# A change to a kernel

A Trainium2 kernel in raw Bass. Each change is traced through the code before it is run; then its result is given, and at the end why.

## The inputs

From the reference program:

~~~python
D_MODEL = 1024
BATCH = 1
SEQ = 512
DEPTH = 1
DEC_BATCH = 8
DEC_SEQ = 1
PAST_LEN = 2048
PAGE_SIZE = 128
MIX_WIDTH = D_MODEL
HEAD_DIM = 64
ATTN_WIDTH = MIX_WIDTH // 2
N_Q_HEADS = ATTN_WIDTH // HEAD_DIM
N_KV_HEADS = 2
GQA_GROUP = N_Q_HEADS // N_KV_HEADS
KV_WIDTH = N_KV_HEADS * HEAD_DIM
WINDOW = 128
GM_WIDTH = MIX_WIDTH - ATTN_WIDTH
GM_GROUPS = 4
GM_DIM = GM_WIDTH // GM_GROUPS
CHUNK = 128
D_FF = 2816
PLE_DIM = 256
IN_COLS = ATTN_WIDTH + 2 * KV_WIDTH + 2 * GM_WIDTH
SPLITS = (ATTN_WIDTH, ATTN_WIDTH + KV_WIDTH, ATTN_WIDTH + 2 * KV_WIDTH,
          ATTN_WIDTH + 2 * KV_WIDTH + GM_WIDTH)
RMS_EPS = 1e-6
LN_EPS = 1e-5
ATTN_SCALE = HEAD_DIM ** -0.5
kernel_name = "hymba_swa_sink_gmlp_macaron_step"
_drawn_inputs = setup_inputs
def setup_inputs(seed: int = 0) -> dict:
    key = jax.random.key(seed)
    ks = iter(jax.random.split(key, 40))
    f32 = jnp.float32
    L, D, F = DEPTH, D_MODEL, D_FF
    def nrm(shape, scale):
        return jax.random.normal(next(ks), shape, f32) * scale
    def gain(shape):
        return 1.0 + nrm(shape, 0.05)
    return {
        "x_prompt": nrm((BATCH, SEQ, D), 1.0),
        "x_sample": nrm((DEC_BATCH, DEC_SEQ, D), 1.0),
        "cache_k_win": nrm((L, DEC_BATCH, WINDOW, N_KV_HEADS, HEAD_DIM), 1.0),
        "cache_v_win": nrm((L, DEC_BATCH, WINDOW, N_KV_HEADS, HEAD_DIM), 1.0),
        "p_prompt": nrm((L, BATCH, SEQ, PLE_DIM), 1.0),
        "p_sample": nrm((L, DEC_BATCH, DEC_SEQ, PLE_DIM), 1.0),
        "g_ffn1": gain((L, D)),
        "w1_ffn1": nrm((L, D, F), D ** -0.5),
        "w3_ffn1": nrm((L, D, F), D ** -0.5),
        "w2_ffn1": nrm((L, F, D), F ** -0.5),
        "g_mix": gain((L, D)),
        "w_in": nrm((L, D, IN_COLS), D ** -0.5),
        "b_in": nrm((L, IN_COLS), 0.02),
        "attn_sinks": nrm((L, N_Q_HEADS), 0.5),
        "gm_ln_g": gain((L, GM_WIDTH)),
        "gm_ln_b": nrm((L, GM_WIDTH), 0.02),
        "gm_w_s": nrm((L, GM_GROUPS, CHUNK, CHUNK), CHUNK ** -0.5),
        "gm_b_s": 1.0 + nrm((L, GM_GROUPS, CHUNK), 0.1),
        "w_out": nrm((L, MIX_WIDTH, D), MIX_WIDTH ** -0.5),
        "b_out": nrm((L, D), 0.02),
        "g_ffn2": gain((L, D)),
        "w1_ffn2": nrm((L, D, F), D ** -0.5),
        "w3_ffn2": nrm((L, D, F), D ** -0.5),
        "w2_ffn2": nrm((L, F, D), F ** -0.5),
        "g_ple": gain((L, D)),
        "w_ple_gate": nrm((L, D, D), D ** -0.5),
        "w_ple_proj": nrm((L, PLE_DIM, D), PLE_DIM ** -0.5),
        "g_final": gain((D,)),
    }
def setup_inputs(seed=0):
    import zlib
    import numpy as np
    out = dict(_drawn_inputs(seed))
    spreads = {}
    factors = {'attn_sinks': 8.0, 'gm_ln_b': 2.855, 'b_out': 3.337, 'g_ffn2': 3.458, 'g_ple': 169.957}
    for name, (base, spread) in spreads.items():
        noise = np.random.default_rng([zlib.crc32(name.encode()), seed]).standard_normal(out[name].shape)
        drawn = base * np.exp(spread * noise) if base else spread * noise
        out[name] = __import__('jax').numpy.asarray(drawn.astype(out[name].dtype))
    for name, factor in factors.items():
        out[name] = (out[name] * factor).astype(out[name].dtype)
    return out
~~~

## The kernel

This version passes the check below. Parts that the changes do not touch are left out, as marked.

~~~python
import collections
from contextlib import ExitStack
import concourse.bass as bass
from concourse import mybir
F32 = mybir.dt.float32
F32R = mybir.dt.float32r
I32 = mybir.dt.int32
ALU = mybir.AluOpType
ACT = mybir.ActivationFunctionType
AX_X = mybir.AxisListType.X
P = 128
D, FF, PLE = 1024, 2816, 256
TP, TS = 512, 8
T = TP + TS
HALF = T // 2
NB = TP // P
KD, KF, KP = D // P, FF // P, PLE // P
HD, NQ, NKV, GQ = 64, 8, 2, 4
GM, GG = 512, 4
W = 128
# ... lines 21 to 33 left out
ITEM_UNIT = (3, 4, 5, 6, 7, 8, 9, 10)
C_BOUT, C_Q, C_K, C_V, C_U, C_G, C_FIN, C_LNG, C_LNB, N_COLS = 32, 40, 44, 45, 46, 50, 54, 62, 66, 70
# ... lines 36 to 43 stand in the diff
X_DIRECT = (0, 1, 4, 5, 6, 7)
X_BY_DVE = (2, 3)
# ... lines 46 to 51 left out
CHUNKS = ((0, 1), (9, 10))
DN_CHUNKS = ((2, 3, 4, 5), (6, 7, 8))
H_SLOT = (2, 3, 0, 1, 2, 3, 0, 1, 2, 3, 0)
UNITS = ()
for pair_ in range(2, KF // 2):
    UNITS += (("up", pair_, 0),)
    for chunk_, pairs_ in enumerate(DN_CHUNKS):
        if pair_ == pairs_[-1] + 1:
            UNITS += tuple(("dn", chunk_, i) for i in range(KD // 2))
    UNITS += (("up", pair_, 1),)
# ... lines 62 to 68 stand in the diff
UNIT_STEPS = ("w_sum13", "w_hi_a", "w_sum24", "w_hi_13", "w_lo_a", "w_hi_24", "w_lo_13", "w_hi_22", "w_lo_24",
              "w_lo_22")
def ffn_loads():
# ... lines 72 to 84 stand in the diff
        if kind == "up":
            return [("w", "up", n) for n in arg[0]]
        return [("w", "down", arg[0], m) for m in arg[1]]
# ... lines 88 to 98 left out
    at = {}
    def put(n, place, *what):
# ... lines 101 to 108 stand in the diff
        put(n + 1, "d", ("h", p))
        if p not in DN_PAIRS:
            put(n + 1, "e", ("h_hi", p), ("h_lo", p))
        else:
            put(n + 1, "e", ("h_hi", p), ("h_sum", p), ("hs_hi", p))
            if any(p == pairs[-1] for pairs in DN_CHUNKS):
                put(n + 1, "f", ("h_lo", p), ("hs_lo", p))
            else:
                put(n + 2, "b", ("h_lo", p))
                put(n + 2, "c", ("hs_lo", p))
    def finish(n):
        kind, p, i = UNITS[n]
        if kind == "dn":
# ... lines 122 to 128 stand in the diff
                steps += side[n]
        elif kind == "unit":
            n, = arg
# ... lines 132 to 137 stand in the diff
            steps.append(("prod", n, 1))
            if behind:
                steps.append(("comb", n - 1))
            steps += at.get((n, "a"), []) + q[0]
            steps += [("prod", n, 5), ("seed", n)] + q[1] + at.get((n, "b"), [])
            if behind:
                steps.append(("prod", n - 1, 4))
            steps += [("snap", n, 5)] + q[2] + at.get((n, "c"), []) + [("prod", n, 6)]
            if behind:
                steps += finish(n - 1)
            steps += at.get((n, "d"), []) + q[3] + [("prod", n, 2), ("snap", n, 6)] + at.get((n, "e"), []) + q[4]
            if is_dn:
                steps.append(("dn_b", n))
            steps.append(("prod", n, 3))
# ... lines 152 to 157 stand in the diff
            q = [ahead[a:b] for a, b in zip([0] + cut, cut)]
# ... lines 159 to 177 stand in the diff
        return [("in", u) for u in range(N_IN)]
    return [("gate", 0), ("proj", 0), ("proj", 1)] + [("gate", m) for m in range(1, KD)]
def weight_plan(steps):
    done, count = {}, 0
    for s in range(2):
        for kind, *arg in steps:
# ... lines 184 to 195 left out
        for key in (last_keys(0) + [("out", m) for m in range(KD)] if s == 0 else last_keys(1)):
            count += 1
            done[key] = count
    used, arrived = [0] * 14, collections.Counter()
    cell, slot, free, raw, index = {}, {}, {}, {}, {}
    def tile(key, s_, parts=1):
        c = SLOT_CELL[s_]
        slot[key], cell[key] = s_, c
        free[key] = max(used[c], used[c + 1])
        used[c] = used[c + 1] = done[key]
        arrived[s_] += 16 * parts
        raw[key] = arrived[s_]
        index[key] = len(index)
    for s in range(2):
        half = s
        for kind, *arg in ffn_loads():
            if kind == "unit":
# ... lines 213 to 215 left out
                b = 7 * half
                cell[key], slot[key] = b, half
                for r, (name, *_) in PRODUCT.items():
                    free[(name, s, j)] = used[b + CELL[name]]
                    used[b + CELL[name]] = done[("prod", s, j, r)]
                for name, lane, parts in (("a11", 3 * half, 1), ("a12", 6 + half, 1),
# ... lines 222 to 227 stand in the diff
                    order = (1, 2, 0) if s == 1 and kind == "up" and arg[0][0] == 0 else (0, 1, 2)
                    tile(key, 3 * half + order[r])
            half = 1 - half
        if s == 0:
            n = 0
            for key in last_keys(0) + [("out", m) for m in range(KD)]:
# ... lines 234 to 240 left out
def mixer_steps():
# ... lines 242 to 272 left out
    def put(u, k, *stages):
        extra[(u, k)] = list(stages) + extra.get((u, k), [])
# ... lines 275 to 288 left out
    steps = []
# ... lines 290 to 299 left out
def hybrid_decoder_layer(nc, a, o):
    steps = mixer_steps()
    ffn = ffn_steps()
    done, cell, slot, free, raw, index = weight_plan(ffn)
    with ExitStack() as ctx:
        def sb(name, shape, dt=F32, scope=ctx):
            return scope.enter_context(nc.sbuf_tensor(name, shape, dt))
        def skip(scope, nbytes, name):
            sb(name, [P, nbytes // 4], scope=scope)
        def sem(name):
            return ctx.enter_context(nc.semaphore(name))
# ... lines 311 to 332 left out
        with ExitStack() as s:
            wh = sb("w_hi", [P, 14, 512], F32R, s)
            with ExitStack() as under:
                w_raw = sb("w_raw", [P, 14, 512], scope=under)
            wl = sb("w_lo", [P, 14, 512], F32R, s)
# ... lines 338 to 342 left out
            with ExitStack() as under:
                skip(under, 4 * Q * 4, "skip_t4")
                h_hi = sb("h_hi", [P, KD, T], F32R, under)
                h_lo = sb("h_lo", [P, KD, T], F32R, under)
            hop_hi = sb("hop_hi", [P, 4, 7, Q], F32R, s)
            with ExitStack() as under:
                hop = sb("hop", [P, 4, 7, Q], scope=under)
            hop_lo = sb("hop_lo", [P, 4, 7, Q], F32R, s)
# ... lines 351 to 419 left out
        raw_in = [sem(f"raw_in{i}") for i in range(10)]
        w_hi_ready, w_lo_ready = sem("w_hi_ready"), sem("w_lo_ready")
        unit_done = sem("unit_done")
# ... lines 423 to 434 left out
        sq_added = sem("sq_added")
        stat_summed, root_ready = sem("stat_summed"), sem("root_ready")
        stat_spread, rstd_ready = sem("stat_spread"), sem("rstd_ready")
# ... lines 438 to 443 stand in the diff
        seeded, snapped, combined = sem("seeded"), sem("snapped"), sem("combined")
        kept_added, x_added = sem("kept_added"), sem("x_added")
        w_negated, down_lo, out_lo = sem("w_negated"), sem("down_lo"), sem("out_lo")
        lo_in = [sem(f"lo_in{i}") for i in range(2)]
        xn_made, xo_summed = sem("xn_made"), sem("xo_summed")
        xo_hi_ready, xo_lo_ready = sem("xo_hi_ready"), sem("xo_lo_ready")
        mix_in = sem("mix_in")
        cache_in, ws_in = sem("cache_in"), sem("ws_in")
# ... lines 452 to 487 left out
        def pair(i, width=HALF):
            return ps[:, 2 * i:2 * i + 2, 0:width]
# ... lines 490 to 492 left out
            return ap.rearrange("p (h t) -> p h t", h=2)
        def col(c):
# ... lines 495 to 501 stand in the diff
        def w_cells(t, s, n, name, count=1):
            c = cell[("unit", s, n)] + CELL[name]
            return t[:, c:c + count, 0:k_tiles(n) * P]
        def w_second(s, n, i):
            width = k_tiles(n) * P
            return w_a2[:, (N_UNIT * s + n) % 2, i * width:(i + 1) * width].unsqueeze(1)
        def w_part(s, n, k_half, m):
# ... lines 509 to 512 left out
            k0, k1 = 2 * DN_CHUNKS[p][0], 2 * DN_CHUNKS[p][-1] + 2
# ... lines 514 to 519 left out
        def slot_read(s, p):
            before = [q for q in range(p) if H_SLOT[q] == H_SLOT[p]]
            if not before:
                return done[("up", s, N_STD - 1)]
            if before[-1] in CHUNKS[0]:
                return done[("down", s, 0, KD - 1)]
            c = next(c for c in range(len(DN_CHUNKS)) if before[-1] in DN_CHUNKS[c])
            return done[("prod", s, UNIT_OF[("dn", c, KD // 2 - 1)], 4)]
        def h_rows(p):
            return (2, T4 + 1, T4 - B22) if p in DN_PAIRS else (2, 4, 1)
        t4 = tt[:, 0:2, :].rearrange("p a (h t) -> p (a h) t", h=2)
        def flat(ap):
            return ap.rearrange("p a t -> p (a t)")
        def banks(first, step):
            return ps[:, first:first + step + 1:step, 0:HALF]
# ... lines 535 to 550 stand in the diff
            elif key in down_index:
                eng.wait_ge(down_lo, down_index[key] + 1)
            elif key in first_out:
                eng.wait_ge(out_lo, first_out.index(key) + 1)
            elif key in first_up:
                eng.wait_ge(up_lo, first_up.index(key) + 1)
            elif key in late_gates:
                eng.wait_ge(gate_lo, late_gates.index(key) + 1)
            else:
                i = summed.index(key)
                eng.wait_ge(lo_in[i % 2], 16 * (i // 2 + 1))
        def std_key(s, arg):
            kind, *rest = arg
            if kind == "next":
                return last_keys(s)[rest[0]]
            return (kind, s, *rest)
        w_dram = {n: a[n][0].rearrange("(k p) c -> p k c", p=P)
# ... lines 568 to 570 left out
        down_names = ("w2_ffn1", "w2_ffn2")
# ... lines 572 to 575 left out
        def _(sp_):
            def slot_free(key):
                if free[key]:
                    sp_.wait_ge(unit_done, free[key])
            def load(key, src):
                slot_free(key)
                kn = src.shape[1]
                dst = w_at(w_raw, key).rearrange("p (k c) -> p k c", k=kn)
                sp_.dma_start(dst, src).then_inc(raw_in[slot[key]], 16)
            def load_unit(s, n):
# ... lines 586 to 590 left out
                if UNITS[n][0] == "up":
                    _, p, i = UNITS[n]
                    c0 = (2 * p + 1) * P
                    sp_.dma_start(w_a2[:, g % 2, :].rearrange("p (k c) -> p k c", k=KD),
                                  w_dram[up_names[s][i]][:, :, c0:c0 + P]).then_inc(raw_in[8 + g % 2], 16)
                else:
                    for r in range(2):
                        sp_.dma_start(w_second(s, n, r).rearrange("p o (k c) -> p (o k) c", k=kn), w_part(s, n, r, 1)
                                      ).then_inc(raw_in[8 + g % 2], 16)
                for r, name in enumerate(("a11", "a12")):
                    slot_free((name, s, n))
                    lane = 6 + slot[("unit", s, n)] if r else 3 * slot[("unit", s, n)]
                    sp_.dma_start(w_cells(w_raw, s, n, name).rearrange("p o (k c) -> p (o k) c", k=kn),
                                  w_part(s, n, r, 0)).then_inc(raw_in[lane], 16)
            def load_ffn(s, first=0):
                for kind, *arg in ffn_loads():
                    if kind == "unit":
                        load_unit(s, arg[0])
                    elif kind == "up":
# ... lines 610 to 615 stand in the diff
                        for m in ms:
                            load(("down", s, c, m), w_dram[down_names[s]][:, k0:k1, m * P:(m + 1) * P])
            for h, landed in enumerate((x_in, x_in_right)):
                for b in range(NB):
                    part = slice(h * 512, (h + 1) * 512)
                    sp_.dma_start(x_rows[:, b, part], a["x_prompt"][0, b * P:(b + 1) * P, part]).then_inc(landed[b], 16)
# ... lines 622 to 625 left out
            for name in ("g_mix", "g_ffn2", "g_ple", "b_out"):
                sp_.dma_start(rows[r0:r0 + 8, :], a[name][0].rearrange("(k p) -> k p", p=P)).then_inc(rows_in, 16)
# ... lines 628 to 638 left out
            for u, name in enumerate(IN_ORDER):
                key = ("in", u)
                c0 = offset[name[0]] + (int(name[1]) * P if name[0] in "ug" else 0)
                if name[0] == "q":
                    j = int(name[1])
                    slot_free(key)
                    for c in range(NKV):
                        src = w_dram["w_in"][:, :, c * 256 + j * HD:c * 256 + (j + 1) * HD]
                        dst = w_at(w_raw, key).rearrange("p (k c d) -> p k c d", k=KD, c=NKV)[:, :, c, :]
# ... lines 648 to 651 left out
            for m in range(KD):
                key = ("out", m)
                slot_free(key)
                dst = w_at(w_raw, key).rearrange("p (k c) -> p k c", k=KD)
# ... lines 656 to 673 left out
            for b in (2, 3):
                sp_.wait_ge(y_ready[b], 2)
                sp_.dma_start(o["y_prompt"][0, b * P:(b + 1) * P, :], y[:, b, :]).then_inc(out_done, 16)
            sp_.wait_ge(y_ready[NB], 2)
            sp_.dma_start(o["y_sample"].rearrange("b t d -> (b t) d"), y[0:TS, NB, :]).then_inc(out_done, 16)
            sp_.wait_ge(y_ready[0], 2)
            sp_.dma_start(o["y_prompt"][0, 0:P, :], y[:, 0, :]).then_inc(out_done, 16)
            sp_.wait_ge(out_done, 16 * 13)
        @block.scalar
        def _(act):
            def split_hi(key):
                act.wait_ge(raw_in[slot[key]], raw[key])
                nc.scalar.activation(w_at(wh, key), w_at(w_raw, key), ACT.Copy).then_inc(w_hi_ready, 1)
                if key in summed:
                    act.wait_ge(w_hi_ready, index[key] + 1)
# ... lines 689 to 698 stand in the diff
                nc.scalar.activation(rstd[:, 0:TP], ps[:, 6, :], ACT.Copy).then_inc(rstd_ready, 1)
# ... lines 700 to 707 stand in the diff
                            pass
                        else:
                            act.wait_ge(h_ready, 13 * s + f)
                        act.wait_ge(a_ready, 4 * s + f + 1)
                        nc.scalar.activation(tb, ta, ACT.Silu).then_inc(silu_ready, 1)
                    elif kind == "up" and arg[0] == 1:
                        spread(2 * s)
                    elif kind == "xo_hi":
# ... lines 716 to 719 left out
                        else:
                            act.wait_ge(xo_summed, 4 * s + 1 + (T1, T3, T2, T4).index(op))
                        nc.scalar.activation(xo_at(xo_hi, op), xo_at(xo_raw, op),
                                             ACT.Copy).then_inc(xo_hi_ready, 1)
                    elif kind == "w_hi_a":
                        j, = arg
                        half = slot[("unit", s, j)]
# ... lines 727 to 755 left out
                    elif kind == "snap":
# ... lines 757 to 759 left out
                        act.wait_ge(unit_done, done[("prod", s, j, r)])
                        if g:
                            act.wait_ge(combined, g)
                        nc.scalar.activation(snap[:, 0 if r == 5 else 1, :], ps[:, b + 2 if r == 5 else b, 0:Q], ACT.Copy,
                                             scale=1.0 if UNITS[j][0] == "up" else 0.5).then_inc(snapped, 1)
                    elif kind == "silu":
# ... lines 766 to 769 left out
                        act.wait_ge(combined, g + 1)
                        nc.scalar.activation(t4[:, 2:4, :], t4[:, 2:4, :], ACT.Silu)
                        act.wait_ge(unit_done, done[("prod", s, j, 4)])
                        act.wait_ge(h_ready, 13 * s + 4 + p - 2)
# ... lines 774 to 780 stand in the diff
                                             ACT.Copy).then_inc(h_hi_ready, 1)
                    elif kind == "hs_hi":
                        p, = arg
                        act.wait_ge(h_summed, 3 * (len(DN_PAIRS) * s + p - 1))
                        act.wait_ge(unit_done, slot_read(s, p))
                        nc.scalar.activation(flat(hop_hi[:, H_SLOT[p], 3:7, :]), flat(hop[:, H_SLOT[p], 3:7, :]),
                                             ACT.Copy).then_inc(hs_hi_ready, 1)
                    elif kind == "x_add" and arg[0]:
                        x_hi(2 * s + 1, arg[1])
                    elif kind == "p_split" and s:
                        act.wait_ge(p_ready, KP)
                        nc.scalar.activation(p_hi[:], p_t[:], ACT.Copy).then_inc(pple_hi, 1)
# ... lines 793 to 853 left out
            for kind, *arg in steps:
# ... lines 855 to 870 left out
                elif kind == "evac":
# ... lines 872 to 882 left out
                    else:
                        dst = {"q": q_t[:, j, :], "k": k_t[:], "v": v_t[:]}[name[0]]
# ... lines 885 to 1004 left out
        def _(pool):
            def split_lo(key):
# ... lines 1007 to 1018 left out
                pool.wait_ge(w_hi_ready, index[key] + 1)
                nc.gpsimd.tensor_tensor(w_at(wl, key), w_at(w_raw, key), w_at(wh, key).bitcast(F32),
                                        ALU.subtract).then_inc(w_lo_ready, 1)
            def clear_ssq(stat):
                if stat > 1:
                    pool.wait_ge(stat_summed, stat - 1)
                nc.gpsimd.memset(ssq[:], 0.0).then_inc(sq_added, 1)
            def add_square(stat, m):
                pool.wait_ge(sq_added, 9 * stat - 8)
                pool.wait_ge(sq_made, 8 * stat + m - 7)
# ... lines 1029 to 1035 stand in the diff
                        g = N_UNIT * s + j
                        pool.wait_ge(a22_negated, g + 1)
                        if g > 1:
                            pool.wait_ge(lo22_in[g % 2], 16 * (g // 2))
                        pool.dma_start(w_cells(wl, s, j, "a22").rearrange("p o (k c) -> p (o k) c", k=k_tiles(j)),
                                       w_part(s, j, 1, 1), accum_op=ALU.add).then_inc(lo22_in[g % 2], 16)
                    elif kind == "x_add" and arg[0]:
                        if arg[1] == 0:
                            pool.wait_ge(combined, N_UNIT * (s + 1))
# ... lines 1045 to 1095 left out
        def _(dve):
# ... lines 1097 to 1127 left out
            def x_lo(stat, m):
                dve.wait_ge(xg_hi_ready, 8 * stat + m + 1)
                nc.vector.scalar_tensor_tensor(out=xg[stat][1][:, m, :], in0=x[:, m, :], scalar=col(8 * stat + m),
                                               in1=xg[stat][0][:, m, :].bitcast(F32),
                                               op0=ALU.mult, op1=ALU.subtract).then_inc(xg_lo_ready, 1)
            def take_turned(dst, p):
                nc.vector.tensor_copy(dst[:, 0:TP], ps[:, 2 * p, :])
                return nc.vector.tensor_copy(dst[:, TP:T], ps[:, 2 * p + 1, 0:TS])
            def ffn_stage(s):
# ... lines 1137 to 1147 stand in the diff
                        if f == 0:
                            dve.wait_ge(rstd_ready, 2 * (2 * s + 1))
                        else:
                            dve.wait_ge(silu_ready, 13 * s + f)
                        dve.wait_ge(unit_done, done[("up", s, 2 * f)])
                        nc.vector.tensor_tensor(halves(ta), pair(STD_PAIR[2 * f]), halves(rstd[:]),
                                                ALU.mult).then_inc(a_ready, 1)
                    elif kind == "swi_b":
# ... lines 1156 to 1159 left out
                        dve.wait_ge(unit_done, done[("up", s, 2 * f + 1)])
# ... lines 1161 to 1239 left out
                    elif kind == "comb":
# ... lines 1241 to 1245 left out
                        if kind_ == "up":
                            dve.wait_ge(snapped, 2 * g + 2)
                            if i == 0:
                                dve.wait_ge(h_ready, 13 * s + 4 + p - 2)
                                dst = t4[:, 2:4, :]
                            else:
                                dve.wait_ge(unit_done, slot_read(s, p))
                                dst = hop[:, H_SLOT[p], slice(*h_rows(p)), :]
# ... lines 1254 to 1269 left out
                    elif kind == "dn_a":
# ... lines 1271 to 1273 left out
                        dve.wait_ge(unit_done, done[("prod", s, j, 3)])
# ... lines 1275 to 1277 left out
                    elif kind == "dn_d":
# ... lines 1279 to 1281 left out
                        dve.wait_ge(unit_done, done[("prod", s, j, 4)])
                        nc.vector.scalar_tensor_tensor(out=x[:, m, 0:Q], in0=ps[:, 3 * (j % 2), 0:Q], scalar=0.5,
                                                       in1=x[:, m, 0:Q], op0=ALU.mult, op1=ALU.add).then_inc(x_added, 1)
                    elif kind == "h":
                        p, = arg
                        j = UNIT_OF[("up", p, 1)]
                        g = N_UNIT * s + j
# ... lines 1289 to 1296 stand in the diff
                    elif kind == "h_sum":
                        p, = arg
                        h = hop[:, H_SLOT[p]]
                        before = 3 * (len(DN_PAIRS) * s + p - 2)
                        dve.wait_ge(h_ready, 13 * s + 4 + p - 1)
                        nc.vector.tensor_tensor(h[:, T1:T3 + 1, :], h[:, T4:T4 + 1, :].broadcast_to([P, 2, Q]),
                                                h[:, B11:B22 + 1, :], ALU.subtract).then_inc(h_summed, 1)
                        dve.wait_ge(h_summed, before + 1)
                        nc.vector.tensor_tensor(h[:, T2, :], h[:, B22, :], h[:, T1, :], ALU.subtract).then_inc(h_summed, 1)
                        dve.wait_ge(h_summed, before + 2)
# ... lines 1307 to 1313 stand in the diff
                        nc.vector.tensor_tensor(flat(hop_lo[:, H_SLOT[p], 0:n, :]), flat(hop[:, H_SLOT[p], 0:n, :]),
                                                flat(hop_hi[:, H_SLOT[p], 0:n, :]).bitcast(F32),
                                                ALU.subtract).then_inc(h_lo_ready, 1)
                    elif kind == "hs_lo":
                        p, = arg
                        dve.wait_ge(hs_hi_ready, len(DN_PAIRS) * s + p - 1)
                        nc.vector.tensor_tensor(flat(hop_lo[:, H_SLOT[p], 3:7, :]), flat(hop[:, H_SLOT[p], 3:7, :]),
                                                flat(hop_hi[:, H_SLOT[p], 3:7, :]).bitcast(F32),
                                                ALU.subtract).then_inc(hs_lo_ready, 1)
                    elif kind == "x_add":
                        c, m = arg
                        dve.wait_ge(unit_done, done[("down", s, c, m)])
                        if c:
                            dve.wait_ge(x_added, N_ADDED * (s + 1))
# ... lines 1328 to 1340 stand in the diff
                dve.wait_ge(x_turned, m + 1)
                nc.vector.tensor_copy(x[:, m, 0:TP], ps[:, X_BANK[m], :]).then_inc(x_by_dve, 1)
            def first_x_lo(m):
# ... lines 1344 to 1348 left out
                nc.vector.scalar_tensor_tensor(out=h_lo[:, m, 0:TP], in0=src, scalar=col(m),
                                               in1=h_hi[:, m, 0:TP].bitcast(F32), op0=ALU.mult,
                                               op1=ALU.subtract).then_inc(xg_lo_ready, 1)
# ... lines 1352 to 1400 left out
            for kind, *arg in steps:
# ... lines 1402 to 1433 left out
                elif kind == "soft":
                    i = arg[0]
                    j, bp, c0 = i // 2, i % 2, 16 * (i % 2)
                    dst = probs[:, bp]
# ... lines 1438 to 1457 left out
                elif kind == "p_scale":
# ... lines 1459 to 1464 left out
                    for r in range(2):
                        for c in range(NKV):
                            item = probs[:, i % 2, c, r, 0:keys(i % 2, r)]
                            at = c0 + 12 + 2 * c + r
# ... lines 1469 to 1680 left out
        def _(pe):
# ... lines 1682 to 1700 left out
            def stat_sum(stat):
                pe.wait_ge(sq_added, 9 * stat)
                for b in range(NB):
                    turn(ps[:, 6, b * P:(b + 1) * P], ssq[:, b * P:(b + 1) * P])
                pe.transpose(ps[0:TS, 7, P:2 * P], ssq[:, TP:T], ident[:]).then_inc(stat_summed, 1)
            def stat_out(stat):
                pe.wait_ge(root_ready, stat + 1)
                for b in range(NB):
                    turn(ps[:, 6, b * P:(b + 1) * P], rs[:, b:b + 1].broadcast_to([P, P]))
                turn(ps[:, 7, 8:8 + TS], rs[0:TS, NB:NB + 1].broadcast_to([TS, P]), TS).then_inc(stat_spread, 1)
# ... lines 1711 to 1716 left out
            def product(s, n, r):
# ... lines 1718 to 1725 left out
                if n == 0:
                    pe.wait_ge(xo_lo_ready, 7 * s + XO_ORDER.index(op) + 1)
                if r == 1:
# ... lines 1729 to 1735 stand in the diff
                            pe.wait_ge(x_added, N_ADDED * s + KD + KD // 2 * p + i_ + 1)
                        elif i_:
                            pe.wait_ge(h_ready, 13 * s + 4 + p - 1)
                        else:
                            pe.wait_ge(silu_ready, 13 * s + 4 + p - 1)
                elif r == 5 and n >= 2:
                    pe.wait_ge(combined, N_UNIT * s + n - 1)
# ... lines 1743 to 1751 left out
                cc = cell[("unit", s, n)] + CELL[name]
                for k in range(kn):
                    if kind == "up":
                        hi = xo_hi[:, op, k, :]
                        lo = xo_t4_lo[:, k, :] if op == T4 else xo_lo[:, op, k, :]
                    else:
                        p = DN_CHUNKS[c][k]
                        hi, lo = hop_hi[:, H_SLOT[p], op, :], hop_lo[:, H_SLOT[p], op, :]
                        if i == 0 and op < T1:
                            pe.wait_ge(h_lo_ready, 11 * s + p + 1)
                        elif i == 0:
                            pe.wait_ge(hs_lo_ready, len(DN_PAIRS) * s + p - 1)
                    for t, (w, m_) in enumerate(((wh, hi), (wh, lo), (wl, hi))):
                        ins = pe.matmul(ps[:, b, 0:Q], w[:, cc, k * P:(k + 1) * P], m_,
                                        start=(first and k == 0 and t == 0), stop=(k == kn - 1 and t == 2),
# ... lines 1767 to 1773 stand in the diff
                    if c:
                        if m == 0:
                            pe.wait_ge(x_added, N_ADDED * (s + 1))
                        elif m == 1:
                            pe.wait_ge(silu_ready, 13 * s + 13)
                        elif m == 2:
                            pe.wait_ge(combined, g0 + N_UNIT)
                        else:
                            pe.wait_ge(x_ready, 16 * s + (1, 2, 3, 5, 6)[m - 3])
# ... lines 1783 to 1790 stand in the diff
                for k in {None: range(kn), 0: range(2), 1: range(2, kn)}[part]:
# ... lines 1792 to 1798 stand in the diff
                            ins = pe.matmul(ps[:, bank + step * h, 0:HALF], w[:, cc, k % 4 * P:(k % 4 + 1) * P],
                                            m_[:, H_SLOT[p], row, :], start=(k == 0 and n == 0),
                                            stop=(k == kn - 1 and n == 2))
                if part != 0:
                    ins.then_inc(unit_done, 1)
            def first_stat_out():
# ... lines 1805 to 1807 left out
            def ffn_stage(s, vectors=None):
                src = xg[2 * s]
                for kind, *arg in ffn:
                    if kind == "up":
                        n, = arg
                        ready, between = None, []
                        if n < 3:
                            if s:
                                pe.wait_ge(x_ready, 8 + 6 + n)
# ... lines 1817 to 1827 stand in the diff
                            pe.wait_ge(rstd_ready, 2 * (2 * s + 1))
                        elif n == 4:
                            pe.wait_ge(a_ready, 4 * s + 1)
                        elif n == 5:
                            pe.wait_ge(ab_ready, 4 * s + 1)
                        elif n == 6:
                            pe.wait_ge(a_ready, 4 * s + 2)
# ... lines 1835 to 1879 left out
            for kind, *arg in steps:
# ... lines 1881 to 1953 left out
                elif kind == "scores":
# ... lines 1955 to 1966 left out
                    for c in range(NKV):
                        part = slice(c * HD, (c + 1) * HD)
                        for r in range(2):
                            b = 2 * bp + r
                            k0 = max(b - 1, 0) * W
# ... lines 1972 to 2156 left out
~~~

## The check

Each version is built for the chip and then run in the instruction-level simulator with its race detector on. The run must end, and the outputs must be finite and agree with the reference within bounds. A version can fail by a data race, a semaphore race, a deadlock, NaN or inf, wrong values, a read of memory that it has not written, or a refusal by the build. The simulator fills memory that was never written with NaN and refuses most reads of bytes that still belong to an earlier tile.

## Change 1, to the kernel above

~~~diff
--- before.py
+++ after.py
@@ -36,8 +36,8 @@
 Q = HALF
 N_IN = 14
 SLOT_CELL = (1, 3, 5, 8, 10, 12)
-MIX_SLOTS = (3, 2, 0, 1)
-LAST_SLOTS = (5, 0, 1, 2, 3, 4)
+MIX_SLOTS = (3, 0, 2, 1)
+LAST_SLOTS = (3, 0, 1, 2, 5, 4)
 CELL = {"a22": 0, "a11": 1, "a12": 2, "s1": 3, "s3": 4, "s2": 5, "s4": 6}
 B21, B11, B22, T1, T3, T2, T4 = range(7)
 X_BANK = (2, 3, 4, 5, 6, 4, 5, 7)
@@ -62,7 +62,9 @@
 UNIT_OF = {unit_: n for n, unit_ in enumerate(UNITS)}
 DN_PAIRS = tuple(p for pairs_ in DN_CHUNKS for p in pairs_)
 GROUPS = ((0, 1), (2, 3, 4), (5, 6, 7))
-LAST_GROUPS = ((0, 1, 2), (3, 4, 5), (6, 7))
+LAST_LOADS = ((0, 1), (2, 3), (4, 5), (6,), (7,))
+LAST_CELL = (1, 5, 3, 0, 0)
+LAST_LOAD = (0, 0, 1, 1, 2, 2, 3, 4)
 N_STD = 8
 N_UNIT = len(UNITS)
 N_ADDED = KD + KD // 2 * len(DN_CHUNKS)
@@ -72,13 +74,11 @@
     loads = [("up", (0, 1, 2)), ("up", (3, 4, 5)), ("up", (6, 7)), ("unit", 0)]
     loads += [("down", 0, ms) for ms in GROUPS]
     loads += [("unit", n) for n in range(1, N_UNIT)]
-    return loads + [("down", 1, ms) for ms in LAST_GROUPS]
+    return loads + [("last",)]
 def ffn_steps():
     loads = ffn_loads()
     steps = []
     def prep(i):
-        if i >= len(loads):
-            return [("w", "next", r) for r in range(3)]
         kind, *arg = loads[i]
         if kind == "unit":
             return [(name, arg[0]) for name in UNIT_STEPS]
@@ -101,8 +101,9 @@
         at[(n, place)] = at.get((n, place), []) + list(what)
     put(0, "b", ("h_hi", 0), ("xo_lo", 6))
     put(0, "c", ("swi_b", 3))
-    put(0, "d", ("h_lo", 0), ("h_hi", 1))
-    put(0, "e", ("h_lo", 1))
+    put(0, "d", ("h_lo", 0))
+    put(0, "e", ("h_hi", 1))
+    put(0, "f", ("h_lo", 1))
     for n, (kind, p, i) in enumerate(UNITS):
         if kind == "dn" or i == 0 or n == N_UNIT - 1:
             continue
@@ -122,7 +123,7 @@
             return [("dn_d", n)]
         return [] if i else [("silu", n)]
     for l, (kind, *arg) in enumerate(loads):
-        ahead = prep(l + 1)
+        ahead = prep(l + 1) if kind != "last" and loads[l + 1][0] != "last" else []
         if kind == "up":
             for n in arg[0]:
                 steps.append(("up", n))
@@ -132,6 +133,9 @@
             is_dn = UNITS[n][0] == "dn"
             if loads[l + 1][0] == "unit":
                 q = [ahead[0:1], ahead[1:3], ahead[3:5], ahead[5:7], ahead[7:10]]
+            elif loads[l + 1][0] == "last":
+                q = [[], [("hi", "last", 0)], [("hi", "last", 1), ("lo", "last", 0)],
+                     [("hi", "last", 2), ("lo", "last", 1)], [("lo", "last", 2)]]
             else:
                 q = [[], ahead[0:1], ahead[1:2], ahead[2:3], []]
             behind = loads[l - 1][0] == "unit"
@@ -152,6 +156,17 @@
             if is_dn:
                 steps.append(("dn_a", n))
             steps += at.get((n, "f"), []) + [("prod", n, 7)]
+        elif kind == "last":
+            n, p = N_UNIT - 1, KF // 2 - 1
+            steps += [("down_a", 0), ("comb", n), ("h_right",), ("h_right_hi",), ("h_right_lo",), ("prod", n, 4)]
+            steps += [("down_a", 1), ("h", p), ("h_hi", p), ("down_a", 2), ("h_lo", p)]
+            between = {2: [("hi", "last", 3)], 3: [("lo", "last", 3), ("hi", "last", 4)], 4: [("lo", "last", 4)],
+                       5: [("lo", "next", 0)]}
+            behind = {4: [("hi", "next", 0), ("p_turn", 0)], 5: [("hi", "next", 1), ("p_turn", 1)],
+                      6: [("lo", "next", 1), ("p_split",), ("hi", "next", 2)], 7: [("p_split_lo",), ("lo", "next", 2)]}
+            for m in range(KD):
+                steps += [("down_b" if m < 3 else "down", *(() if m < 3 else (1,)), m), ("x_add", 1, m)]
+                steps += between.get(m, []) + [("x_lo", m)] + behind.get(m, [])
         else:
             c, ms = arg
             cut = [len(ahead) * (r + 1) // len(ms) for r in range(len(ms))]
@@ -159,19 +174,9 @@
             if c == 0 and ms[0] == 0:
                 steps += [("down", 0, 0), ("comb", 0), ("prod", 0, 4)] + q[0] + [("silu", 0), ("x_add", 0, 0)]
                 steps += [("down", 0, 1)] + q[1] + [("x_add", 0, 1)]
-            elif ms[0] == 0:
-                n, p = N_UNIT - 1, KF // 2 - 1
-                steps += [("down_a", 0), ("comb", n)] + ahead[:1] + [("prod", n, 4), ("down_a", 1)]
-                steps += [("h", p), ("h_hi", p), ("down_a", 2), ("h_lo", p)] + ahead[1:]
-                for m in ms:
-                    steps += [("down_b", m), ("x_add", 1, m)]
             else:
                 for r, m in enumerate(ms):
                     steps += [("down", c, m)] + q[r] + [("x_add", c, m)]
-                    if c == 1 and m in (4, 5):
-                        steps.append(("p_turn", m - 4))
-                    elif c == 1 and m == 6:
-                        steps.append(("p_split",))
     return steps
 def last_keys(s):
     if s == 0:
@@ -222,6 +227,18 @@
                                           ("a2", 8 + g % 2, 2 if UNITS[j][0] == "dn" else 1)):
                     arrived[lane] += 16 * parts
                     raw[(name, s, j)] = arrived[lane]
+            elif kind == "last":
+                for j, ms in enumerate(LAST_LOADS):
+                    key = ("last", s, j)
+                    there = half if j < 4 else 1 - half
+                    c = 7 * there + LAST_CELL[j]
+                    lane = SLOT_CELL.index(c) if c in SLOT_CELL else 6 + there
+                    slot[key], cell[key] = lane, c
+                    free[key] = max(used[c:c + len(ms)])
+                    used[c:c + len(ms)] = [done[("down", s, 1, ms[-1])]] * len(ms)
+                    arrived[lane] += 16 * len(ms)
+                    raw[key] = arrived[lane]
+                    index[key] = len(index)
             else:
                 for r, t in enumerate(arg[-1]):
                     key = ("up", s, t) if kind == "up" else ("down", s, arg[0], t)
@@ -438,6 +455,7 @@
         dve_step = sem("dve_step")
         a_ready, silu_ready, ab_ready = sem("a_ready"), sem("silu_ready"), sem("ab_ready")
         h_ready, h_hi_ready, h_lo_ready = sem("h_ready"), sem("h_hi_ready"), sem("h_lo_ready")
+        h_right_made, h_right_hi, h_right_lo = sem("h_right_made"), sem("h_right_hi"), sem("h_right_lo")
         h_summed, hs_hi_ready, hs_lo_ready = sem("h_summed"), sem("hs_hi_ready"), sem("hs_lo_ready")
         w_summed, unit_hi, unit_lo = sem("w_summed"), sem("unit_hi"), sem("unit_lo")
         a22_negated, lo22_in = sem("a22_negated"), [sem(f"lo22_in{i}") for i in range(2)]
@@ -495,7 +513,11 @@
             return cols[:, c:c + 1]
         def w_at(t, key):
             c = cell[key]
-            width = 2 * len(CHUNKS[key[2]]) * P if key[0] == "down" else KD * P
+            width = KD * P
+            if key[0] == "down":
+                width = 2 * len(CHUNKS[key[2]]) * P
+            elif key[0] == "last":
+                width = len(LAST_LOADS[key[2]]) * 2 * len(CHUNKS[1]) * P
             return t[:, c:c + 2, :].rearrange("p a c -> p (a c)")[:, 0:width]
         def k_tiles(n):
             return KD // 2 if UNITS[n][0] == "up" else len(DN_CHUNKS[UNITS[n][1]])
@@ -535,16 +557,18 @@
         def down_banks(c, m):
             if c:
                 return LAST_DOWN_BANKS[m]
-            return ((6, 1), (3, 1))[m % 2]
-        down_index = {key: i for i, key in enumerate(key for key in index if key[0] == "down")}
+            return ((3, 1), (6, 1))[m % 2]
+        down_index = {key: i for i, key in enumerate(key for key in index if key[0] in ("down", "last"))}
         summed = [("up", 0, n) for n in range(4, N_STD)] + [("up", 1, n) for n in range(3, N_STD)]
         first_out = [("in", u) for u in range(8, N_IN)] + [("out", m) for m in range(3)]
         low_steps = [("gemm", u - 2, 7) for u in range(8, N_IN)] + [("gemm", 12, 7), ("gemm", 13, 2), ("out", 0, 4)]
         late_gates = [("gate", m) for m in range(4, KD)]
         first_up = [("up", 0, n) for n in range(4)]
-        by_pool = {key: i for i, key in enumerate(key for key in index if key[0] != "down" and key not in summed
-                                                  and key not in first_out and key not in late_gates
-                                                  and key not in first_up)}
+        next_first = []
+        by_pool = {key: i for i, key in enumerate(key for key in index if key[0] not in ("down", "last")
+                                                  and key not in summed and key not in first_out
+                                                  and key not in late_gates and key not in first_up
+                                                  and key not in next_first)}
         def lo_wait(eng, key):
             if key in by_pool:
                 eng.wait_ge(w_lo_ready, by_pool[key] + 1)
@@ -610,6 +634,15 @@
                         for n in arg[0]:
                             if n >= first:
                                 load(("up", s, n), w_dram[up_names[s][n % 2]][:, :, n // 2 * P:n // 2 * P + P])
+                    elif kind == "last":
+                        k0, k1 = 2 * CHUNKS[1][0], 2 * CHUNKS[1][-1] + 2
+                        for j, ms in enumerate(LAST_LOADS):
+                            key = ("last", s, j)
+                            slot_free(key)
+                            dst = w_at(w_raw, key).rearrange("p (m k c) -> p m k c", m=len(ms), c=P)
+                            for i, m in enumerate(ms):
+                                sp_.dma_start(dst[:, i], w_dram[down_names[s]][:, k0:k1, m * P:(m + 1) * P]
+                                              ).then_inc(raw_in[slot[key]], 16)
                     else:
                         c, ms = arg
                         k0, k1 = 2 * CHUNKS[c][0], 2 * CHUNKS[c][-1] + 2
@@ -689,10 +722,10 @@
                     nc.scalar.activation(w_at(wl, key), w_at(wh, key).bitcast(F32), ACT.Copy,
                                          scale=-1.0).then_inc(w_negated, 1)
             def x_hi(stat, m):
-                act.wait_ge(sq_added, 9 * stat + m - 8)
                 act.wait_ge(x_ready, 8 * stat + m - 7)
                 nc.scalar.activation(xg[stat][0][:, m, :], x[:, m, :], ACT.Copy,
                                      scale=col(8 * stat + m)).then_inc(xg_hi_ready, 1)
+                act.wait_ge(sq_added, 9 * stat + m - 8)
                 nc.scalar.activation(sq[:], x[:, m, :], ACT.Square).then_inc(sq_made, 1)
             def spread(stat):
                 act.wait_ge(stat_spread, stat + 1)
@@ -700,8 +733,14 @@
                 nc.scalar.activation(rstd[:, TP:T], ps[:, 7, 8:8 + TS], ACT.Copy).then_inc(rstd_ready, 1)
             def ffn_stage(s):
                 for kind, *arg in ffn:
-                    if kind == "w":
+                    if kind in ("w", "hi"):
                         split_hi(std_key(s, arg))
+                    elif kind == "h_right_hi":
+                        p = KF // 2 - 1
+                        act.wait_ge(h_right_made, s + 1)
+                        act.wait_ge(unit_done, slot_read(s, p))
+                        nc.scalar.activation(flat(hop_hi[:, H_SLOT[p], 2:4, :]), flat(hop[:, H_SLOT[p], 2:4, :]),
+                                             ACT.Copy).then_inc(h_right_hi, 1)
                     elif kind == "swi_a":
                         f, = arg
                         if f == 0:
@@ -774,7 +813,7 @@
                         nc.scalar.activation(t4[:, 0:2, :], ps[:, b:b + 2, 0:Q], ACT.Silu).then_inc(silu_ready, 1)
                     elif kind == "h_hi":
                         p, = arg
-                        n = 3 if p in DN_PAIRS else 4
+                        n = 3 if p in DN_PAIRS else 4 if p < 2 else 2
                         act.wait_ge(h_ready, 13 * s + (2 * p + 2 if p < 2 else 4 + p - 1))
                         act.wait_ge(unit_done, slot_read(s, p))
                         nc.scalar.activation(flat(hop_hi[:, H_SLOT[p], 0:n, :]), flat(hop[:, H_SLOT[p], 0:n, :]),
@@ -1029,7 +1068,7 @@
                 nc.gpsimd.tensor_tensor(ssq[:], ssq[:], sq[:], ALU.add).then_inc(sq_added, 1)
             def ffn_stage(s):
                 for kind, *arg in ffn:
-                    if kind == "w":
+                    if kind == "w" or kind == "lo" and arg[0] == "next":
                         split_lo(std_key(s, arg))
                     elif kind == "w_lo_22":
                         j, = arg
@@ -1137,11 +1176,23 @@
                 if s:
                     dve.wait_ge(out_done, 16 * 8)
                 for kind, *arg in ffn:
-                    if kind == "w" and arg[0] == "down":
+                    if kind == "w" and arg[0] == "down" or kind == "lo" and arg[0] == "last":
                         key = std_key(s, arg)
                         dve.wait_ge(w_hi_ready, index[key] + 1)
                         nc.vector.tensor_tensor(w_at(wl, key), w_at(w_raw, key), w_at(wh, key).bitcast(F32),
                                                 ALU.subtract).then_inc(down_lo, 1)
+                    elif kind == "h_right":
+                        p = KF // 2 - 1
+                        dve.wait_ge(silu_ready, 13 * s + 13)
+                        dve.wait_ge(combined, N_UNIT * (s + 1))
+                        right = hop[:, H_SLOT[p], 2:4, :]
+                        nc.vector.tensor_tensor(right, right, t4[:, 2:4, :], ALU.mult).then_inc(h_right_made, 1)
+                    elif kind == "h_right_lo":
+                        p = KF // 2 - 1
+                        dve.wait_ge(h_right_hi, s + 1)
+                        nc.vector.tensor_tensor(flat(hop_lo[:, H_SLOT[p], 2:4, :]), flat(hop[:, H_SLOT[p], 2:4, :]),
+                                                flat(hop_hi[:, H_SLOT[p], 2:4, :]).bitcast(F32),
+                                                ALU.subtract).then_inc(h_right_lo, 1)
                     elif kind == "swi_a":
                         f, = arg
                         n = 4 * s + f
@@ -1289,8 +1340,9 @@
                         b = 3 * (j % 2)
                         dve.wait_ge(silu_ready, 13 * s + 4 + p - 1)
                         dve.wait_ge(combined, g + 1)
-                        right = hop[:, H_SLOT[p], slice(*h_rows(p)), :]
-                        nc.vector.tensor_tensor(right, right, t4[:, 2:4, :], ALU.mult)
+                        if p in DN_PAIRS:
+                            right = hop[:, H_SLOT[p], slice(*h_rows(p)), :]
+                            nc.vector.tensor_tensor(right, right, t4[:, 2:4, :], ALU.mult)
                         dve.wait_ge(unit_done, done[("prod", s, j, 4)])
                         nc.vector.tensor_tensor(hop[:, H_SLOT[p], B21:B11 + 1, :], t4[:, 0:2, :], ps[:, b:b + 2, 0:Q],
                                                 ALU.mult).then_inc(h_ready, 1)
@@ -1307,7 +1359,7 @@
                         nc.vector.tensor_tensor(h[:, T4, :], h[:, B21, :], h[:, T2, :], ALU.subtract).then_inc(h_summed, 1)
                     elif kind == "h_lo":
                         p, = arg
-                        n = 3 if p in DN_PAIRS else 4
+                        n = 3 if p in DN_PAIRS else 4 if p < 2 else 2
                         dve.wait_ge(h_hi_ready, 11 * s + p + 1)
                         if n == 3:
                             dve.wait_ge(h_summed, 3 * (len(DN_PAIRS) * s + p - 1))
@@ -1328,13 +1380,13 @@
                         nc.vector.scalar_tensor_tensor(out=halves(x[:, m, :]), in0=banks(*down_banks(c, m)), scalar=0.5,
                                                        in1=halves(x[:, m, :]), op0=ALU.mult,
                                                        op1=ALU.add).then_inc(x_ready if c else x_added, 1)
-                        if c:
-                            x_lo(2 * s + 1, m)
+                    elif kind == "x_lo":
+                        x_lo(2 * s + 1, *arg)
                     elif kind == "p_turn" and s:
                         k, = arg
                         dve.wait_ge(p_turned, k + 1)
                         take_turned(p_t[:, k, :], 3 - k).then_inc(p_ready, 1)
-                    elif kind == "p_split" and s:
+                    elif kind == "p_split_lo" and s:
                         dve.wait_ge(pple_hi, 1)
                         nc.vector.tensor_tensor(p_lo[:], p_t[:], p_hi[:].bitcast(F32), ALU.subtract).then_inc(pple_lo, 1)
             def x_copy(m):
@@ -1729,7 +1781,7 @@
                     if n == 0:
                         pe.wait_ge(ab_ready, 4 * s + 3)
                     elif n == 1:
-                        pe.wait_ge(x_added, N_ADDED * s + KD)
+                        pe.wait_ge(x_added, N_ADDED * s + KD - 1)
                     else:
                         kind_, p, i_ = UNITS[n - 2]
                         if kind_ == "dn":
@@ -1767,7 +1819,8 @@
                                         skip_group_check=True)
                 ins.then_inc(unit_done, 1)
             def down(s, c, m, part=None):
-                key = ("down", s, c, m)
+                key = ("last", s, LAST_LOAD[m]) if c else ("down", s, 0, m)
+                at = cell[key] + (m - LAST_LOADS[LAST_LOAD[m]][0] if c else 0)
                 g0 = N_UNIT * s
                 if part != 1:
                     lo_wait(pe, key)
@@ -1783,8 +1836,10 @@
                             if m == 5:
                                 pe.wait_ge(h_ready, 13 * s + 13)
                     elif m == 0:
+                        pe.wait_ge(a_ready, 4 * s + 4)
+                    elif m == 1:
                         pe.wait_ge(ab_ready, 4 * s + 4)
-                    elif m > 1:
+                    else:
                         pe.wait_ge(x_added, N_ADDED * s + m - 1)
                 kn = 2 * len(CHUNKS[c])
                 bank, step = down_banks(c, m)
@@ -1792,7 +1847,9 @@
                     p = CHUNKS[c][k // 2]
                     if m == 0 and k % 2 == 0:
                         pe.wait_ge(h_lo_ready, 11 * s + p + 1)
-                    cc = cell[key] + k // 4
+                    if c and m == 0 and p == KF // 2 - 1:
+                        pe.wait_ge(h_right_lo, s + 1)
+                    cc = at + k // 4
                     for n, (w, m_) in enumerate(((wh, hop_hi), (wh, hop_lo), (wl, hop_hi))):
                         for h in range(2):
                             row = (B21, B22)[h] if k % 2 else (B11, T1)[h]
@@ -1817,11 +1874,11 @@
                             if n == 0:
                                 ready = (xg_lo_ready, 16 * s)
                                 if s:
-                                    between = [(6, lambda: stat_sum(2))]
+                                    between = [(7, lambda: stat_sum(2))]
                             elif n == 1:
                                 if not s:
                                     pe.wait_ge(x_by_act, 2)
-                                between = [(6, lambda: stat_out(2))] if s else [(3, vectors), (6, first_stat_out)]
+                                between = [(7, lambda: stat_out(2))] if s else [(3, vectors), (6, first_stat_out)]
                             elif not s:
                                 pe.wait_ge(x_by_act, 6)
                         elif n == 3:
~~~

### Trace

1. Hunks in diff order.
 - Slots: `MIX_SLOTS` and `LAST_SLOTS` are reordered (cells of the tiles after each FFN).
 - `LAST_LOADS`, `LAST_CELL`, `LAST_LOAD` replace `LAST_GROUPS`; the last down weights become one `("last",)` load.
 - `at`: `h_lo`/`h_hi` of pairs 0 and 1 move one place later in unit 0.
 - Unit steps: `hi`/`lo` of last 0..2 enter unit 25. A new branch schedules `h_right`, the downs, `x_lo`, `p_turn`, `p_split_lo`.
 - `weight_plan`: cells, lanes and counts for "last".
 - Three new semaphores, `h_right_*`.
 - `w_at` width, `down_banks` parity, `down_index`, `by_pool`.
 - SP loads for "last"; `x_hi` waits later for `sq`.
 - ACT/DVE: `h_right*` steps; `h_hi`/`h_lo` take 2 rows for `p >= 2` outside `DN_PAIRS`; `h` multiplies `right` only for `DN_PAIRS`.
 - PE: unit 1 waits `KD - 1`; `down` uses the new keys and waits; statistic sums move from 6 to 7.

2. Unit count. Pairs 2..10 give 18 "up" units and 8 "dn" units, so N_UNIT = 26. Loads: 3 ups, unit 0, 3 groups, units 1..25, "last", which is index 32. `half` starts at s and flips each load, so "last" has half = s, unit 24 (index 30) has s, and unit 25 has 1-s.

3. Cells. For s = 0, j0 takes cells 1,2; j1 5,6; j2 3,4; j3 0; j4 7. `free[key] = max(used[c:c + len(ms)])` covers each cell, and `slot_free(key)` waits for it before the DMA. j4 sits in the half of unit 25 and waits through the same line for whichever product last read that cell; the `PRODUCT` table is not shown. `w_at` takes `c:c+2` then cuts to 1024 or 512 elements; the largest start for s = 1 is 5+7 = 12, ending at 14. In bounds.

4. Does PE index the same bytes? `at = cell[key] + (m - LAST_LOADS[LAST_LOAD[m]][0])`: m=0 gives offset 0, m=5 gives 5-4 = 1, m=7 gives 0. SP writes `dst[:, i]` as 4 blocks of 128, which is one 512-wide cell; PE reads `k % 4 * P` with kn = 4. Sizes agree.

5. Do lanes and orders match? Two DMAs add 32 on the lane, and `arrived[lane] += 16 * len(ms)` counts 32, so ACT waits for the full total, as the Trainium skill's page on DMA asks. `index` order is last 0..4 then next; ACT issues `hi` last 0,1,2 in unit 25, 3 after m=2, 4 after m=3, then next 0,1,2. DVE's `lo` order is also 0..4, matching `down_index`. Pool takes only `lo` of "next". These counts close.

6. Could the new waits circle? In unit 25, `hi last 0` precedes `lo last 0`, and the loads of j0..j2 need only unit 24's cells. `prod 25,4` is placed before the first `down_b`, and `hi last 4` comes after m=3. `h_right` waits `silu_ready` 13s+13 and `combined` 26(s+1), both issued earlier (`comb` 25 is just before it). `h_right_hi` waits `h_right_made`, then `h_right_lo` waits `h_right_hi`. No circle appears in the printed lines.

7. Banks. `((3, 1), (6, 1))[m % 2]` puts even m in banks 3,4. The last even m is 6, whose `x_add` makes x_added = N_ADDED*s+7 = `KD - 1`, the value on which unit 1 waits. m=0 now waits `a_ready` and m=1 `ab_ready`; `STD_PAIR` and part of `product` are left out, so bank owners beyond these cannot be confirmed.

8. `x_hi`: the wait on `sq_added` now stands between the gain copy and the square. `sq` is still written only after the earlier sum was added; the copy touches only `xg`. Closed by the moved `act.wait_ge(sq_added, 9 * stat + m - 8)`.

9. Which pairs are affected by `if p in DN_PAIRS` in `h`? DN_PAIRS = 2..8 and `CHUNKS[1]` = (9, 10), so both 9 and 10 lose the multiply `right * t4[:, 2:4, :]`. The replacement `h_right` fixes `p = KF // 2 - 1`, which is 10. Pair 9 is unit 23 = ("up", 9, 1); its steps are `put(n + 1, "d", ("h", p))` and `put(n + 1, "e", ("h_hi", p), ("h_lo", p))` in unit 24. Is any other step made for 9's right rows? "h_right" is appended once, in the "last" branch, after `comb` 25, with no argument. None covers 9.

10. Follow pair 9. `h_rows(9)` = (2, 4, 1), and `comb` writes rows 2:4 of hop slot H_SLOT[9] = 3. `h` now writes only rows B21:B11+1 = 0:2. `h_hi` has n = 2 (`4 if p < 2 else 2`), so `hop_hi[:, 3, 0:2]` alone is written; `h_lo` likewise. Yet `down(s, 1, m)` reads `row = (B21, B22)[h] if k % 2 else (B11, T1)[h]`: for h = 1, rows 2 and 3 of slot 3 in both hop_hi and hop_lo.

11. What do those rows hold? Slot 3 serves pairs 1, 5 and 9. Pair 5's `h_hi` wrote hop_hi rows 0:3 and its `hs_hi` rows 3:7, so rows 2 and 3 are finite leftovers of pair 5. `hop_lo` is allocated after `hop` leaves its scope, over the same bytes, so its rows 2:4 hold the unmultiplied combination of pair 9. Nothing is NaN, and PE's wait on `h_lo_ready` follows these writes, so ordering does not fail there. The right-half tokens of pair 9 are multiplied as pair 5's high part plus an un-gated product, for every m and both FFNs.

12. Could the aliased rows be refused instead? The bytes of hop_lo rows 2:4 were last written through `hop`, so a refusal of another tile's bytes is a smaller possibility. The hop_hi leftovers are under their own name, so they are read without complaint.

13. Weighing. The lost right half of pair 9 occurs on every schedule and corrupts 260 of 520 token columns by a whole pair of the hidden width, far beyond rounding. Races over hidden banks are only possible. Forecast: the run ends with finite, wrong outputs.

Verdict before the run: it gives wrong values (chance of passing: 4 in 100).

### Result

The version read memory that it had not written, or went out of bounds.

~~~text
RuntimeError: Attempt to read data for sbuf tensor hop_lo (id: 35) accessed memory that's potentially conflicting with
  - hop (line 323, 
~~~

## Trying a fix

Steps 9 to 12 found it: the refused `hop_lo` read (id 35), whose bytes conflict with `hop` (line 323; the message is cut there), fits pair 9's rows 2:4. Restoring pair 9's multiply and four-row splits supplies them; only pair 10 has `h_right`.

~~~diff
--- before.py
+++ after.py
@@ -814,5 +814,5 @@
                     elif kind == "h_hi":
                         p, = arg
-                        n = 3 if p in DN_PAIRS else 4 if p < 2 else 2
+                        n = 3 if p in DN_PAIRS else 4 if p < KF // 2 - 1 else 2
                         act.wait_ge(h_ready, 13 * s + (2 * p + 2 if p < 2 else 4 + p - 1))
                         act.wait_ge(unit_done, slot_read(s, p))
@@ -1341,5 +1341,5 @@
                         dve.wait_ge(silu_ready, 13 * s + 4 + p - 1)
                         dve.wait_ge(combined, g + 1)
-                        if p in DN_PAIRS:
+                        if p < KF // 2 - 1:
                             right = hop[:, H_SLOT[p], slice(*h_rows(p)), :]
                             nc.vector.tensor_tensor(right, right, t4[:, 2:4, :], ALU.mult)
@@ -1360,5 +1360,5 @@
                     elif kind == "h_lo":
                         p, = arg
-                        n = 3 if p in DN_PAIRS else 4 if p < 2 else 2
+                        n = 3 if p in DN_PAIRS else 4 if p < KF // 2 - 1 else 2
                         dve.wait_ge(h_hi_ready, 11 * s + p + 1)
                         if n == 3:
~~~

Pair 9 again gets its right half multiplied after `combined`, and all four rows of `hop_hi` and `hop_lo` are written before `h_lo_ready` reaches PE. Pair 10 keeps its early right half and its two-row splits. No semaphore count or allocation changes. The remaining risk is a race over banks or weight cells in left-out lines, which the refused read would have hidden; it weighs less than the closed fault. Chance of passing: 82 in 100.

The patched version passed the check.

The pass bears out that the fault lay in the three lines that treat pair 9. By the code, the refused `hop_lo` read comes from the narrowed `h_lo` alone, while the missing product and the narrowed `h_hi` would have given wrong values behind it. The patched version was not run on a chip. The patch cures it: PE again reads gated values, fully split. Pair 10 keeps its separate right half, so no part of the change is given up. A `h_right` pass for pair 9 would be another place, with more counts to keep. No run tested the three edits apart.

## Why change 1 failed

The deciding rule is in the check: most reads of bytes that still belong to an earlier tile are refused. Before the change, `n = 4` let `h_lo` write all of pair 9's rows under the new name before PE read them. By the code a chip would also be harmed: it would multiply pair 5's old `hop_hi` rows and, in place of the low part, pair 9's ungated combination (not run).

The trace in hindsight. Steps 9 to 11 reached the true cause; step 12 chose the wrong symptom. It wrote that the bytes "were last written through `hop`, so a refusal of another tile's bytes is a smaller possibility", without weighing the check's plain sentence that most such reads are refused. The refusal comes when PE reads them, most likely at the first `down_a` matmul on `hop_lo` row 3, long before outputs are compared. Step 13 ranked only races against wrong values and dropped step 12 altogether; its forecast that the run ends with finite outputs is false.

Step 11 is right about the leftovers: row 3 of `hop_hi` holds the high part of pair 5's `T1` sum, written by `hs_hi`, while row 2 comes from its `h_hi`. No second fault was named; the hidden banks of step 7 stayed open, and the patched version passed with them unchanged. Step 1 misreads one hunk, without effect on the verdict: only pair 1's `h_hi` and `h_lo` move one place later in unit 0, while pair 0's stay at "b" and "d".

To carry over. When a split narrows the rows written in place over an aliased tensor, list every index that the new condition catches and every row still read. Most reads of a row left under the old name are refused by this simulator, before any wrong value can be compared; a chip would read the old bytes.
